# A change to a kernel

A Trainium2 kernel in Tile. Each change is traced through the code before it is run; then its result is given, and at the end why.

## The inputs

From the reference program:

~~~python
D_MODEL = 1024
BATCH = 1
SEQ = 512
DEPTH = 1
GDN_HEADS = 8
GDN_HEAD_DIM = 128
GDN_WIDTH = GDN_HEADS * GDN_HEAD_DIM
SSD_HEADS = 16
SSD_HEAD_DIM = 64
SSD_WIDTH = SSD_HEADS * SSD_HEAD_DIM
SSD_GROUPS = 2
SSD_STATE = 128
BC_WIDTH = SSD_GROUPS * SSD_STATE
MIX_WIDTH = GDN_WIDTH + SSD_WIDTH
CONV_K = 7
CHUNK = 64
N_EXPERTS = 16
EXPERT_FF = 512
EC_FACTOR = 2
EPS = 1e-6
DT_MIN = 1e-3
DT_MAX = 0.1
CONV_CH = 3 * GDN_WIDTH + SSD_WIDTH + 2 * BC_WIDTH
GATE_CH = GDN_WIDTH + SSD_WIDTH
SCALAR_CH = 4 * GDN_HEADS + 2 * SSD_HEADS
PROJ_OUT = CONV_CH + GATE_CH + SCALAR_CH
F32 = jnp.float32
DEPTH_2 = 2
N_META = 16
HEAD_DIM = 64
N_Q_HEADS = 8
N_KV_HEADS = 2
GROUP = N_Q_HEADS // N_KV_HEADS
ATTN_WIDTH = N_Q_HEADS * HEAD_DIM
KV_WIDTH = N_KV_HEADS * HEAD_DIM
WINDOW = 128
BLOCK = 128
CONV_CH_2 = D_MODEL // 2
CONV_WIDTH = 31
N_BUCKETS = 32
MAX_DISTANCE = 128
D_FF = 2816
N_EXPERTS_2 = 8
TOP_K = 2
D_EXPERT = 1408
N_DENSE = (DEPTH_2 + 1) // 2
N_MOE = DEPTH_2 // 2
def setup_inputs(seed=0):
    out = dict(first_inputs(seed))
    for name, value in second_inputs(seed + 1).items():
        if name != "x":
            out[name + "_2"] = value
    return out
def setup_inputs(seed=0):
    import zlib
    import numpy as np
    out = dict(_drawn_inputs(seed))
    spreads = {}
    factors = {'conv_b': 3.436,
     'gdn_norm_w': 4.659,
     'ssd_D': 6.439,
     'ssd_norm_w': 3.305,
     'norm2_w': 3.162,
     'conv_b_2': 7.308,
     'conv_ln_g_2': 8.0,
     'conv_ln_b_2': 8.0,
     'sinks_2': 21.462,
     'rel_bias_2': 3.278}
    for name, (base, spread) in spreads.items():
        noise = np.random.default_rng([zlib.crc32(name.encode()), seed]).standard_normal(out[name].shape)
        drawn = base * np.exp(spread * noise) if base else spread * noise
        out[name] = __import__('jax').numpy.asarray(drawn.astype(out[name].dtype))
    for name, factor in factors.items():
        out[name] = (out[name] * factor).astype(out[name].dtype)
    return out
~~~

## The kernel

This version passes the check below. Parts that the changes do not touch are left out, as marked.

~~~python
import math
from contextlib import ExitStack
import numpy as np
import concourse.bass as bass
import concourse.tile as tile
from concourse import mybir
F32 = mybir.dt.float32
F32R = mybir.dt.float32r
BF16 = mybir.dt.bfloat16
I32 = mybir.dt.int32
U32 = mybir.dt.uint32
AF = mybir.ActivationFunctionType
# ... lines 13 to 15 left out
P = 128
D = 1024
T = 512
NT = 4
KD = 8
# ... lines 21 to 23 left out
LN_EPS = 1e-5
# ... lines 25 to 81 left out
def rsqrt(k, v, n, p=P, col=False):
    nc = k.nc
    y = k.tiny.tile([P, n], F32, name="rs_y")
    q = k.tiny.tile([P, n], F32, name="rs_q")
    t = k.tiny.tile([P, n], I32, name="rs_t")
    nc.vector.tensor_scalar(t[:p], v.bitcast(I32), 1, None, op0=ALU.logical_shift_right)
    nc.vector.tensor_scalar(y[:p].bitcast(I32), t[:p], -1.0, float(0x5F3759DF), op0=ALU.mult, op1=ALU.add)
    if col:
        z = k.tiny.tile([P, n], F32, name="rs_z")
        nc.vector.tensor_scalar_mul(z[:p], v, -0.5)
    for _ in range(3):
        if col:
            nc.vector.scalar_tensor_tensor(q[:p], y[:p], y[:p], z[:p], op0=ALU.mult, op1=ALU.mult)
        else:
            nc.vector.tensor_tensor(q[:p], y[:p], y[:p], op=ALU.mult)
            nc.vector.scalar_tensor_tensor(q[:p], q[:p], -0.5, v, op0=ALU.mult, op1=ALU.mult)
        nc.vector.scalar_tensor_tensor(y[:p], q[:p], 1.5, y[:p], op0=ALU.add, op1=ALU.mult)
    return y[:p]
def split_w(k, raw, kc, w, tag="w"):
# ... lines 101 to 103 left out
    nc.scalar.activation(hi, raw, AF.Copy)
    (nc.gpsimd if k.lo_pool else nc.vector).tensor_tensor(lo, raw, hi.bitcast(F32), op=ALU.subtract)
    return hi, lo
def load_w(k, src):
    kc, w = src.shape[1:]
    raw = k.wp.tile([P, kc, w], F32, name="wraw", tag="wraw", bufs=3)
    k.nc.sync.dma_start(raw, src)
    return split_w(k, raw, kc, w)
def mm3(nc, out, wh, wl, ah, al, kc, ws=slice(None), ts=slice(None), first=True, last=True):
    n = 3 * kc
    j = 0
    for kk in range(kc):
        for w, a in ((wh, ah), (wh, al), (wl, ah)):
# ... lines 117 to 128 left out
def norm1(k, pool, ps):
# ... lines 130 to 134 left out
    with k.tc.tile_pool(name="n1", bufs=4) as tp:
        for c in range(NT):
            xt = tp.tile([P, D], F32, name="xt")
            nc.sync.dma_start(xt, k.i["x"][c * P:(c + 1) * P, :])
            sq = tp.tile([P, D], F32, name="sq", bufs=2)
# ... lines 140 to 142 left out
            nc.vector.tensor_scalar(v, ss, 1.0 / D, EPS, op0=ALU.mult, op1=ALU.add)
            r = rsqrt(k, v, 1)
            nt = tp.tile([P, D], F32, name="nt")
# ... lines 146 to 157 left out
    tag, bufs = k.mm[k.mmi]
    return ps.tile(shape, F32, name=name, tag=tag, bufs=bufs)
def proj_chunk(k, ps, nh, nl, src):
    w = src.shape[2]
    wh, wl = load_w(k, src)
    po = prod_bank(k, ps, [P, T], "po")
    mm3(k.nc, po[:w], wh, wl, nh, nl, KD)
    return po[:w]
def conv_silu(k, pool, po, ch, name, bufs=2, tag=None):
# ... lines 167 to 181 left out
def scal_stage(k, pool, tmp, ps, nh, nl):
# ... lines 183 to 217 left out
    nb = slice(0, 16)
    nc.vector.tensor_scalar(az[:, :, nb], z[:, :, nb], 0.0, None, op0=ALU.is_ge)
    nc.vector.tensor_tensor(az[:, :, nb], az[:, :, nb], e[:, :, nb], op=ALU.max)
    nc.vector.tensor_scalar_add(a[:, :, nb], e[:, :, nb], 1.0)
    nc.vector.reciprocal(a[:, :, nb], a[:, :, nb])
    nc.vector.tensor_tensor(xc, dtc, row(nA), op=ALU.mult)
    nc.vector.tensor_tensor(xc[:, :, nb], az[:, :, nb], a[:, :, nb], op=ALU.mult)
# ... lines 225 to 261 left out
def decay(k, pool, ps, d, r, bufs, want_eg=False, gb=4):
# ... lines 263 to 277 left out
def gdn_front(k, pool, ps, nh, nl, h, out):
# ... lines 279 to 298 left out
    rk = rsqrt(k, sk, NT)
# ... lines 300 to 346 left out
def gdn_pair(k, pool, ps, h0, fr, fill, store):
# ... lines 348 to 456 left out
        be = k.tiny.tile([P, NT], F32, name="be")
# ... lines 458 to 484 left out
        at = {(hi, di): step if di == 0 else NT - 1 - step for hi, di in sys}
# ... lines 486 to 517 left out
    for hi in range(2):
# ... lines 519 to 525 left out
        ro = rsqrt(k, vv, NT)
        on = pool.tile([P, NT, P], F32, name="on", tag="eg", bufs=2)
        nc.vector.tensor_tensor(on, op, bcol(ro, P), op=ALU.mult)
# ... lines 529 to 578 left out
def ssd_gate(k, pool, ps, nh, nl, g, out):
    nc = k.nc
    for half in range(2):
        ws = []
        for kh in range(2):
            raw = k.wp.tile([P, 2, 4, P], F32, name="zraw", tag="wraw", bufs=3)
            nc.sync.dma_start(raw, k.i["w_z"][g, half, kh])
            ws.append(split_w(k, raw.rearrange("p a k f -> p (a k) f"), KD, P))
# ... lines 587 to 602 left out
def ssd_group(k, pool, ps, g, fr, zs, fill, store):
# ... lines 604 to 611 left out
    for f in range(4):
        y = t4(f"y{f}")
        Db = k.D[:, g * 8 + 2 * f:g * 8 + 2 * f + 2]
# ... lines 615 to 629 left out
        py = ps.tile([P, NT, P], F32, name="py", tag="o", bufs=2)
# ... lines 631 to 685 left out
    r = rsqrt(k, vv, NT)
# ... lines 687 to 695 left out
def out_part(k, wk, ps, h, c0, n, hi, lo):
    nc = k.nc
    for f in range(KD):
        wh, wl = load_w(k, k.i["w_out"][f, c0 // 8][:, c0 % 8:c0 % 8 + n])
        po = prod_bank(k, ps, [P, T], "po2")
        j = 0
        for kk in range(n):
            for w, a in ((wh, hi), (wh, lo), (wl, hi)):
# ... lines 704 to 716 left out
    def tile(self, shape, dtype, name, tag=None, bufs=1):
        tag = tag or name
        return (self.b if tag in self.tags else self.a).tile(shape, dtype, name=name, tag=tag, bufs=bufs)
# ... lines 720 to 737 left out
def mixer(k, mixd, nx, open_h):
    nc, tc = k.nc, k.tc
    k.mm, k.mmi = BANKS, 0
    with ExitStack() as st:
# ... lines 742 to 751 left out
        k.D = row_load(k, big, k.i["ssd_D"], "Drow")
        nh, nl = norm1(k, big, ps)
        with tc.tile_pool(name="tp", bufs=1) as tp:
# ... lines 755 to 758 left out
        pool = Split(st.enter_context(tc.tile_pool(name="gdn", bufs=1)),
                     st.enter_context(tc.tile_pool(name="gdn2", bufs=1)),
# ... lines 761 to 768 left out
        with tc.tile_pool(name="gdnb", bufs=1) as k.pb:
# ... lines 770 to 793 left out
        wk = st.enter_context(tc.tile_pool(name="ssx", bufs=1))
# ... lines 795 to 824 left out
        def weights():
            for kk in range(4):
                raw = k.wp.tile([P, 2, 512], F32, name="wraw", tag="wraw", bufs=3)
                nc.sync.dma_start(raw, k.i["w_out_end"][kk])
                for q in range(2):
# ... lines 830 to 832 left out
                    nc.scalar.activation(hi, raw[:, q], AF.Copy)
                    nc.gpsimd.tensor_tensor(lo, raw[:, q], hi.bitcast(F32), op=ALU.subtract)
# ... lines 835 to 871 left out
        for c in range(NT):
            for q in range(2):
                po = ps.tile([P, T], F32, name="po3", tag="g", bufs=4)
                j = 0
                for kk in range(4):
                    wh, wl = wt[kk, q]
                    for a, w in ((hi, wh), (lo, wh), (hi, wl)):
# ... lines 879 to 882 left out
            junk = k.wp.tile([P, D], F32, name="junkr", tag="wlo")
# ... lines 884 to 886 left out
            nc.vector.tensor_scalar(vr, ss, 1.0 / D, EPS, op0=ALU.mult, op1=ALU.add)
            r = rsqrt(k, vr, 1)
# ... lines 889 to 908 left out
        self.slots = [p for p, n in pools for _ in range(n)]
        self.i = 0
    def tile(self):
        p = self.slots[self.i % len(self.slots)]
        self.i += 1
        return p.tile([P, 2048], F32, name="we", bufs=self.slots.count(p))
# ... lines 915 to 924 left out
def expert_choice(k, h1, nx, lg, pool_a, n_a, hm):
# ... lines 926 to 928 left out
    with ExitStack() as st:
# ... lines 930 to 938 left out
        with ExitStack() as s2:
            rp = s2.enter_context(tc.tile_pool(name="ecr", bufs=1))
            wk = s2.enter_context(tc.tile_pool(name="ecrw", bufs=2))
# ... lines 942 to 944 left out
            aff = rp.tile([P, NT, NE], F32, name="aff")
# ... lines 946 to 954 left out
            work = rp.tile([NE, T], F32, name="work")
            nc.vector.tensor_copy(work, pa)
            top = rp.tile([NE, 2, CAP], F32, name="top")
            ti = rp.tile([NE, CAP], U32, name="topi")
# ... lines 959 to 965 left out
            pair = rp.tile([NE, 8], F32, name="pair")
            nc.vector.tensor_reduce(pair, id_[:NE, :NE].rearrange("p (r e) -> p r e", e=2), axis=AX.X, op=ALU.add)
            odd = rp.tile([NE, 2], F32, name="odd")
            nc.vector.tensor_reduce(odd, id_[:NE, :NE].rearrange("p (r e) -> p e r", e=2), axis=AX.X, op=ALU.add)
            spread = rp.tile([NE, 2, 2, CAP], F32, name="spread")
# ... lines 971 to 978 left out
        with ExitStack() as s2:
            yp = s2.enter_context(tc.tile_pool(name="ecy", bufs=1))
            wk = s2.enter_context(tc.tile_pool(name="ecyw", bufs=2))
            ps = s2.enter_context(tc.tile_pool(name="ps4", bufs=1, space=PSUM))
            def gather(r):
                xg = wk.tile([P, D], F32, name="exg", bufs=2)
# ... lines 985 to 989 left out
            for r in range(8):
# ... lines 991 to 1000 left out
                oh = wk.tile([P, T], F32R, name="eoh", bufs=3)
                nc.vector.tensor_scalar(oh, iot, si[:, r:r + 1], None, op0=ALU.is_equal)
# ... lines 1003 to 1034 left out
                ohs.append(oh)
# ... lines 1036 to 1062 left out
def row_stats(k, src, mv):
# ... lines 1064 to 1068 left out
    nc.vector.bn_aggr(mv, stt[:p, :n, :].rearrange("p a b -> p (a b)"))
def norm_scale(k, mv, eps):
    nc = k.nc
    p, c = mv.shape[:2]
    v = k.tiny.tile([P, c], F32, name="nsv")
    nc.vector.tensor_scalar_add(v[:p], mv[:, :, 1], eps)
    r = rsqrt(k, v[:p], c, p)
    m = k.tiny.tile([P, c], F32, name="nsm")
    nc.vector.scalar_tensor_tensor(m[:p], mv[:, :, 0], -1.0, r, op0=ALU.mult, op1=ALU.mult)
    return r, m[:p]
def layer_norm_rows(k, wk, src, dst, g, b, eps, p=P):
# ... lines 1080 to 1084 left out
    mv = k.tiny.tile([P, 2], F32, name="bmv")
    nc.vector.bn_aggr(mv[:p], stt[:p, :n // 512, :].rearrange("p a b -> p (a b)"))
    v = k.tiny.tile([P, 1], F32, name="bv1")
    nc.vector.tensor_scalar_add(v[:p], mv[:p, 1:2], eps)
    r = rsqrt(k, v[:p], 1, p)
    if g is None:
        nc.vector.tensor_scalar(dst, src, mv[:p, 0:1], r, op0=ALU.subtract, op1=ALU.mult)
        return
    t = wk.tile([P, n], F32, name="lnt", bufs=2)
    nc.vector.tensor_scalar(t[:p], src, mv[:p, 0:1], r, op0=ALU.subtract, op1=ALU.mult)
    nc.gpsimd.tensor_tensor(t[:p], t[:p], g[:p], op=ALU.mult)
    nc.vector.tensor_tensor(dst, t[:p], b[:p], op=ALU.add)
class Between:
    def __init__(self, k, pool, n, h1):
        self.k, self.h1 = k, h1
        a, b = (pool.tile([P, 2048], F32, name="we", bufs=n) for _ in range(2))
        self.rows = a[:, :D], a[:, D:], b[:, :D]
        self.junk = b[:, D:]
        for t, n in zip(self.rows, ("final_norm_w", "emb_ln_g_2", "emb_ln_b_2")):
            src = k.i[n]
            k.nc.sync.dma_start(t, bass.AP(tensor=src.tensor, offset=src.offset, ap=[[0, P], [1, D]]))
# ... lines 1106 to 1112 left out
    def chunk(self, c, src):
# ... lines 1114 to 1119 left out
        mv = k.tiny.tile([P, 2], F32, name="bmv")
        row_stats(k, x, mv)
        v = k.tiny.tile([P, 1], F32, name="bv")
        nc.vector.tensor_scalar(v, ss, LN_EPS / D, LN_EPS * EPS, op0=ALU.mult, op1=ALU.add)
        nc.vector.tensor_tensor(v, v, mv[:, 1:2], op=ALU.add)
        s = rsqrt(k, v, 1, P, True)
        nc.vector.scalar_tensor_tensor(x, x, mv[:, 0:1], g, op0=ALU.subtract, op1=ALU.mult)
# ... lines 1127 to 1150 left out
def expand_bias(k, tp, ps, tag, bufs):
# ... lines 1152 to 1155 left out
    oh = tp.tile([33, 640], F32, name="bkt")
    nc.scalar.dma_start(oh, k.i["buckets"])
    ext = tp.tile([NH2, 640], F32, name="ext")
    for c in range(2):
        pe = ps.tile([NH2, 320], F32, name="pe", tag=tag, bufs=bufs)
        nc.tensor.matmul(pe, rel, oh[:, c * 320:(c + 1) * 320], start=True, stop=True)
# ... lines 1162 to 1180 left out
def ln_rows(k, x, g, b, st, pool_add=False):
    nc = k.nc
    p = x.shape[0]
    mv = k.tiny.tile([P, 2], F32, name="lmv")
    nc.vector.bn_aggr(mv[:p], st.rearrange("p a b -> p (a b)"))
    v = k.tiny.tile([P, 1], F32, name="lnv")
    nc.vector.tensor_scalar_add(v[:p], mv[:p, 1:2], LN_EPS)
    r = rsqrt(k, v[:p], 1, p, True)
    nc.vector.scalar_tensor_tensor(x, x, mv[:p, 0:1], g[:p], op0=ALU.subtract, op1=ALU.mult)
# ... lines 1190 to 1205 left out
class RowsOut:
    def __init__(self, k, ps, wo, src, kn, bufs):
        self.k, self.ps, self.wo, self.src, self.kn, self.bufs = k, ps, wo, src, kn, bufs
        self.wt = {}
    def load(self, q, am=None):
        for _ in self.steps(q, am):
            pass
    def steps(self, q, am=None):
# ... lines 1214 to 1217 left out
        for k0 in range(0, kn, 4):
            raws = []
            for ka in range(k0, min(k0 + 4, kn), 2):
                w = min(2, kn - ka)
                raw = k.wp.tile([P, 2, 512], F32, name="wraw", tag="wraw", bufs=3)
                nc.sync.dma_start(raw[:, :w], self.src[ka:ka + w, :, q * 512:(q + 1) * 512].rearrange("k p c -> p k c"))
                for a in range(w):
                    hi = self.wo.tile([P, 512], F32R, name="woh", bufs=self.bufs)
                    lo = self.wo.tile([P, 512], F32R, name="wol", bufs=self.bufs)
                    nc.scalar.activation(hi, raw[:, a], AF.Copy)
                    nc.vector.tensor_tensor(lo, raw[:, a], hi.bitcast(F32), op=ALU.subtract)
                    wt.append((hi, lo))
                    raws.append(raw[:, a])
                yield
            if am is not None:
                for i, raw in enumerate(raws):
                    self.meta_mm(am, k0 + i, raw, k0 == 0, k0 + i + 4 >= kn)
# ... lines 1235 to 1238 left out
    def run(self, ah, al, h, scale, m0=0, am=None, hm=None, wk=None, done=None):
        k, nc, kn, ps = self.k, self.k.nc, self.kn, self.ps
        sts = k.tiny.tile([P, NT + 1, 2, 6], F32, name="rst", bufs=1)
        for q in range(2):
            qs = slice(q * 512, (q + 1) * 512)
            if q not in self.wt:
                self.load(q, am)
            elif am is not None:
                self.pm = ps.tile([P, 512], F32, name="pmeta", tag="t", bufs=2)
                for kk in range(kn):
                    for j in range(2):
                        self.meta_mm(am, kk, self.wt[q][kk][j].bitcast(F32), kk < 4 and j == 0, kk + 4 >= kn and j == 1)
            if am is not None:
                ms = wk.tile([P, 512], F32, name="msum", bufs=1)
                nc.scalar.activation(ms, self.pm, AF.Copy)
                pr = ps.tile([NM, 512], F32, name="pmr", tag="t", bufs=2)
                nc.tensor.matmul(pr, k.c["sel32"], ms, start=True, stop=True)
                nc.vector.scalar_tensor_tensor(hm[:, qs], hm[:, qs], scale, pr, op0=ALU.mult, op1=ALU.add)
                if done:
                    nc.vector.bn_stats(sts[:NM, NT, q, :], hm[:, qs])
                if q and done:
                    done(NT, sts[:NM, NT])
            for c in range(NT):
                po = ps.tile([P, 512], F32, name="pro", tag="d", bufs=2)
                sl = slice(m0 + c * P, m0 + (c + 1) * P)
                j = 0
                for kk in range(kn):
                    wh, wl = self.wt[q][kk]
                    for a, w in ((ah, wh), (al, wh), (ah, wl)):
                        nc.tensor.matmul(po, a[kk][:, sl], w, start=j == 0, stop=j == 3 * kn - 1)
                        j += 1
                hc = h[:, c, qs]
                nc.vector.scalar_tensor_tensor(hc, hc, scale, po, op0=ALU.mult, op1=ALU.add)
                if done:
                    nc.vector.bn_stats(sts[:, c, q, :], hc)
                if q and done:
                    done(c, sts[:, c])
def seg(ap, n):
    return ap.rearrange("p (a b) -> p a b", a=2) if n == L else ap.rearrange("p (a b) -> p a b", a=1)
def lin(k, ps, blocks, ah, al, n, tag="mm", bufs=3, base=0):
# ... lines 1279 to 1283 left out
    nb = len(blocks)
    for bi, (wh, wl) in enumerate(blocks):
        kn = wh.shape[1]
        for a in range(na):
            c0 = base + a * w
            mm3(nc, po[:, a, :w], wh, wl, ah[:, kc:kc + kn], al[:, kc:kc + kn], kn, ts=slice(c0, c0 + w),
                first=bi == 0, last=bi == nb - 1)
# ... lines 1291 to 1294 left out
        self.k, self.wk, self.ps, self.qT, self.kT, self.vt, self.vm, self.oT = k, wk, ps, qT, kT, vt, vm, oT
# ... lines 1296 to 1336 left out
        k, nc, ps, wk = self.k, self.k.nc, self.ps, self.wk
# ... lines 1338 to 1371 left out
        of = os_.rearrange("p h d -> p (h d)")
# ... lines 1373 to 1375 left out
        k, nc, ps, wk, qT, kT, snk = self.k, self.k.nc, self.ps, self.wk, self.qT, self.kT, self.snk
# ... lines 1377 to 1410 left out
        of = os_.rearrange("p h d -> p (h d)")
# ... lines 1412 to 1415 left out
def mix_layer(k, h, hm, hh, hl, layer, finish):
# ... lines 1417 to 1423 left out
    with ExitStack() as st:
# ... lines 1425 to 1432 left out
        slot = lambda nm, shape, tag: ma.tile(shape, F32, name=nm, tag=tag)
# ... lines 1434 to 1485 left out
        at = Attention(k, mb, ps, layer, qT, kT, vt, vm, oT, n, score)
# ... lines 1487 to 1494 left out
        def conv_norm():
            ch = ma.tile([P, 4, n], F32R, name="ch", tag="s0")
            for c0, w in [(m0 + c * P, P) for c in range(NT)] + ([(0, NM)] if m0 else []):
# ... lines 1498 to 1501 left out
                layer_norm_rows(k, mb, pt[:w].rearrange("p f i -> p (f i)"), cn[:w], None, None, LN_EPS, w)
# ... lines 1503 to 1538 left out
        oh = ma.tile([P, 4, n], F32R, name="oh", tag="s1")
        ol = ma.tile([P, 4, n], F32R, name="ol", tag="s2")
        for f in range(4):
            nc.scalar.activation(oh[:, f, :], oT[:, f, :], AF.Copy)
            nc.vector.tensor_tensor(ol[:, f, :], oT[:, f, :], oh[:, f, :].bitcast(F32), op=ALU.subtract)
# ... lines 1544 to 1550 left out
        gb = ma.tile([P, 2, D], F32, name="l1gb", tag="oT")
        for j, nm in enumerate(("ln1_g_2", "ln1_b_2")):
            src = k.i[nm][layer]
            nc.scalar.dma_start(gb[:, j], bass.AP(tensor=src.tensor, offset=src.offset, ap=[[0, P], [1, D]]))
# ... lines 1555 to 1558 left out
        br = {"o": (oh, ol), "c": (ch, cl)}
# ... lines 1560 to 1578 left out
        out.run(mh, ml, h, ALPHA, m0, am, hm, wo, done)
# ... lines 1580 to 1588 left out
def ffn(k, h, hm, hh, hl, finish):
    nc, tc = k.nc, k.tc
    n = L
    with ExitStack() as st:
        pool = st.enter_context(tc.tile_pool(name="ff", bufs=1))
        wk = st.enter_context(tc.tile_pool(name="ffw", bufs=2))
        ps = st.enter_context(tc.tile_pool(name="ps6", bufs=1, space=PSUM))
        g = row_load(k, pool, k.i["ln2_g_2"][0], "l2g")
        b = row_load(k, pool, k.i["ln2_b_2"][0], "l2b")
        am = pool.tile([P, 11, 32], F32, name="fam")
        nc.gpsimd.memset(am, 0.0)
        end = finish(ps)
        late = []
        def done(c, stats):
            ln_rows(k, hm if c == NT else h[:, c, :], g, b, stats)
            late.append(c)
        for half in range(2):
            fh = pool.tile([P, 11, n], F32R, name="fh")
            fl = pool.tile([P, 11, n], F32R, name="fl")
            out = RowsOut(k, ps, pool, k.i["ffn_w_down_2"][half], 11, 11)
            first = out.steps(0)
            for j in range(11):
                c = half * 11 + j
                pg = lin(k, ps, [load_w(k, k.i["ffn_w_gate_2"][c])], hh, hl, n, "mm", 2)
                sg = wk.tile([P, n], F32, name="fsg")
                nc.scalar.activation(seg(sg, n), pg, AF.Silu)
                pu = lin(k, ps, [load_w(k, k.i["ffn_w_up_2"][c])], hh, hl, n, "mm", 2)
                nc.vector.tensor_tensor(seg(sg, n), pu, seg(sg, n), op=ALU.mult)
                nc.gpsimd.tensor_copy(am[:, j, 0:NM], sg[:, 0:NM])
                nc.scalar.activation(fh[:, j, :], sg, AF.Copy)
                nc.vector.tensor_tensor(fl[:, j, :], sg, fh[:, j, :].bitcast(F32), op=ALU.subtract)
                if j > 4:
                    next(first, None)
            out.run([fh[:, j, :] for j in range(11)], [fl[:, j, :] for j in range(11)], h, 1.0 if half else ALPHA, NM, am, hm, wk, done if half else None)
        for c in late:
            end(c)
NE2 = 8
NF2 = 11
class Route:
    def __init__(self, k, pool, dp, h):
        self.k, self.h = k, h
        self.hx = dp.tile([T, D], F32, name="hx")
        self.wr = par_load(k, pool, k.i["router_2"], "mowr")
        self.v8 = pool.tile([P, NT, 8], F32, name="v8")
        self.i8 = pool.tile([P, NT, 8], U32, name="i8")
    def finish(self, ps):
        k, nc, h = self.k, self.k.nc, self.h
        id_ = k.c["ident"]
        def end(c):
            nc.scalar.dma_start(self.hx[c * P:(c + 1) * P, :], h[:, c, :])
            hT = k.wp.tile([P, KD, P], F32, name="mohT", tag="whi")
            for q in range(2):
                pt = tok_T(nc, ps, [h[:, c, (q * 4 + f) * P:(q * 4 + f + 1) * P] for f in range(4)], id_)
                if q:
                    nc.vector.tensor_copy(hT[:, 4:8], pt)
                else:
                    nc.scalar.activation(hT[:, 0:4], pt, AF.Copy)
            pl = ps.tile([NE2, P], F32, name="plr", tag="t", bufs=2)
            for f in range(KD):
                nc.tensor.matmul(pl, self.wr[:, f, :], hT[:, f, :], start=f == 0, stop=f == KD - 1)
            lgT = k.tiny.tile([NE2, P], F32, name="lgT2", bufs=1)
            nc.vector.tensor_copy(lgT, pl)
            lg = ps.tile([P, NE2], F32, name="lg2", tag="t", bufs=2)
            nc.tensor.transpose(lg, lgT, id_[:NE2, :NE2])
            nc.vector.max(self.v8[:, c, :], lg)
            nc.vector.max_index(self.i8[:, c, :], self.v8[:, c, :], lg)
        return end
def moe(k, h, out, rt):
    nc, tc = k.nc, k.tc
    id_ = k.c["ident"]
    with ExitStack() as st:
        rp = st.enter_context(tc.tile_pool(name="mor", bufs=3))
        kp = st.enter_context(tc.tile_pool(name="mok", bufs=1))
        wp = st.enter_context(tc.tile_pool(name="mow", bufs=2))
        wk = st.enter_context(tc.tile_pool(name="mowk", bufs=2))
        dp = st.enter_context(tc.tile_pool(name="mod", bufs=1, space=bass.MemoryType.DRAM))
        ps = st.enter_context(tc.tile_pool(name="ps7", bufs=1, space=PSUM))
        Y = dp.tile([2 * T + 2 * P, D], F32, name="Ymoe")
        hx, v8, i8 = rt.hx, rt.v8, rt.i8
        g = row_load(k, kp, k.i["ln2_g_2"][1], "mog")
        b = row_load(k, kp, k.i["ln2_b_2"][1], "mob")
        iob = kp.tile([P, 256], F32, name="iob")
        nc.gpsimd.iota(iob, pattern=[[1, 256]], base=0, channel_multiplier=0, allow_small_or_imprecise_dtypes=True)
        ids = kp.tile([P, NT, NE2, 4], BF16, name="ids")
        idf = kp.tile([P, NT, 2], F32, name="idf")
        row = kp.tile([P, 2], F32, name="mrow")
        nc.gpsimd.iota(row, pattern=[[P, 2]], base=2 * T, channel_multiplier=1, allow_small_or_imprecise_dtypes=True)
        nc.gpsimd.iota(idf[:, :, 0], pattern=[[0, NT]], base=0, channel_multiplier=1, allow_small_or_imprecise_dtypes=True)
        nc.gpsimd.iota(idf[:, :, 1], pattern=[[P, NT]], base=0, channel_multiplier=0, allow_small_or_imprecise_dtypes=True)
        nc.vector.tensor_copy(ids[:, :, :, 0:2], idf[:, :, None, :].to_broadcast([P, NT, NE2, 2]))
        nc.gpsimd.memset(ids[:, :, :, 3:4], 1.0)
        def fetch(e, j):
            raw = rp.tile([P, KD, 2 * P], F32, name="mraw")
            nc.sync.dma_start(raw, k.i["moe_gu"][e, j])
            rawd = rp.tile([P, D], F32, name="mrawd")
            nc.sync.dma_start(rawd, k.i["moe_d"][e, j])
            return raw, rawd
        ahead_w = [fetch(0, 0)]
        hs = []
        for c in range(NT):
            tag, bufs = ("mxg", 3) if c < 3 else ("mxg2", 1)
            hs.append(wk.tile([P, 2, D], F32R, name="mhs", tag=tag, bufs=bufs))
            nc.scalar.activation(hs[c][:, 0], h[:, c], AF.Copy)
            nc.gpsimd.tensor_tensor(hs[c][:, 1], h[:, c], hs[c][:, 0].bitcast(F32), op=ALU.subtract)
        ej = kp.tile([P, 2, NT], F32, name="ej")
        nc.vector.tensor_copy(ej.rearrange("p j c -> p c j"), i8[:, :, 0:2])
        m = kp.tile([P, 2, NT, NE2], F32, name="mj")
        for j in range(2):
            nc.vector.tensor_tensor(m[:, j], k.c["iota"][:, None, 0:NE2].to_broadcast([P, NT, NE2]),
                                    bcol(ej[:, j, :], NE2), op=ALU.is_equal)
        sel = kp.tile([P, NT, NE2], F32, name="mosel")
        nc.vector.tensor_tensor(sel, m[:, 0], m[:, 1], op=ALU.add)
        nc.vector.tensor_scalar_mul(ids[:, :, :, 2:3], m[:, 1, :, :, None], float(T))
        before = kp.tile([P, NT + 1, NE2], F32, name="before")
        nc.vector.memset(before[:, 0, :], 0.0)
        for c in range(NT):
            nc.vector.tensor_tensor(before[:, c + 1, :], before[:, c, :], sel[:, c, :], op=ALU.add)
        pp = ps.tile([P, NT + 1, NE2], F32, name="ppm", tag="t", bufs=2)
        nc.tensor.matmul(pp, k.c["ones"], before, start=True, stop=False)
        nc.tensor.matmul(pp[:, 0:NT, :], k.c["trif"], sel, start=False, stop=True)
        cnt = kp.tile([1, NE2], I32, name="cnt")
        nc.vector.tensor_copy(cnt, pp[0:1, NT, :])
        key = kp.tile([P, NT, NE2], F32, name="key")
        nc.vector.tensor_tensor(key, pp[:, 0:NT, :], sel, op=ALU.mult)
        nc.vector.tensor_scalar_add(key, key, -1.0)
        def indices(e, b0, idx):
            oh = wk.tile([P, NT, 2 * P], BF16, name="moh")
            kk = key[:, :, e]
            if b0:
                kb = k.tiny.tile([P, NT], F32, name="kb")
                nc.vector.tensor_scalar_add(kb, kk, -float(b0 * P))
                kk = kb
            nc.vector.tensor_tensor(oh, iob[:, None, :].to_broadcast([P, NT, 2 * P]), bcol(kk, 2 * P), op=ALU.is_equal)
            pi = ps.tile([P, 2, 4], F32, name="pidx", tag="t", bufs=2)
            for bb in range(2):
                for c in range(NT):
                    nc.tensor.matmul(pi[:, bb, :], oh[:, c, bb * P:(bb + 1) * P], ids[:, c, e, :],
                                     start=c == 0, stop=c == NT - 1)
            fi = k.tiny.tile([P, 2, 2], F32, name="fidx")
            nc.vector.tensor_reduce(fi[:, :, 0], pi[:, :, 0:2], axis=AX.X, op=ALU.add)
            nc.vector.tensor_reduce(fi[:, :, 1], pi[:, :, 0:3], axis=AX.X, op=ALU.add)
            pad = k.tiny.tile([P, 2], F32, name="ipad")
            nc.vector.tensor_scalar(pad, pi[:, :, 3], 0.0, None, op0=ALU.is_equal)
            nc.vector.tensor_tensor(pad, pad, row, op=ALU.mult)
            nc.vector.tensor_tensor(fi[:, :, 1], fi[:, :, 1], pad, op=ALU.add)
            nc.vector.tensor_copy(idx, fi)
        def idx_tile(name):
            return kp.tile([P, 2, 2], U32, name=name)
        def x_rows(tag="mxg", bufs=3):
            return wk.tile([P, 2, D], F32, name="mxg", tag=tag, bufs=bufs)
        def gather(idx, xg):
            for bb in range(2):
                nc.gpsimd.indirect_dma_start(out=xg[:, bb, :], out_offset=None, in_=hx,
                                             in_offset=bass.IndirectOffsetOnAxis(ap=idx[:, bb, 0:1], axis=0))
        def features(x, xg, nb):
            xh, xl = x
            for q in range(2):
                for bb in range(nb):
                    pt = tok_T(nc, ps, [xg[:, bb, (q * 4 + f) * P:(q * 4 + f + 1) * P] for f in range(4)], id_)
                    dst = (slice(None), slice(q * 4, q * 4 + 4), slice(bb * P, (bb + 1) * P))
                    nc.scalar.activation(xh[dst], pt, AF.Copy)
                    nc.vector.tensor_tensor(xl[dst], pt, xh[dst].bitcast(F32), op=ALU.subtract)
        def x_tiles():
            return [wk.tile([P, KD, 2 * P], F32R, name=n, bufs=2) for n in ("mxh", "mxl")]
        def load(raw, rawd):
            wh = wp.tile([P, KD, 2 * P], F32R, name="mwh")
            wl = wp.tile([P, KD, 2 * P], F32R, name="mwl")
            for q in range(2):
                qs = slice(q * 4, q * 4 + 4)
                nc.scalar.activation(wh[:, qs], raw[:, qs], AF.Copy)
                nc.vector.tensor_tensor(wl[:, qs], raw[:, qs], wh[:, qs].bitcast(F32), op=ALU.subtract)
            dh = wp.tile([P, D], F32R, name="mdh")
            dl = wp.tile([P, D], F32R, name="mdl")
            nc.scalar.activation(dh, rawd, AF.Copy)
            nc.gpsimd.tensor_tensor(dl, rawd, dh.bitcast(F32), op=ALU.subtract)
            return wh, wl, dh, dl
        def run(e, idx, x, nb, ahead={}, early=()):
            n = nb * P
            xh, xl = x
            py = [ps.tile([P, 2, 512], F32, name="py2", tag="y", bufs=2) for _ in range(nb)]
            def down(j, hh, hl, dh, dl):
                for bb in range(nb):
                    sl = slice(bb * P, (bb + 1) * P)
                    for q in range(2):
                        qs = slice(q * 512, (q + 1) * 512)
                        for i, (a, w) in enumerate(((hh, dh), (hh, dl), (hl, dh))):
                            nc.tensor.matmul(py[bb][:, q, :], a[:, sl], w[:, qs], start=j == 0 and i == 0,
                                             stop=j == NF2 - 1 and i == 2)
            late = None
            for j in range(NF2):
                wh, wl, dh, dl = load(*(early[j] if j < len(early) else fetch(e, j)))
                hh = wk.tile([P, 2 * P], F32R, name="mhh")
                hl = wk.tile([P, 2 * P], F32R, name="mhl")
                hg = wk.tile([P, 2 * P], F32, name="mhg")
                if nb == 2:
                    pg = ps.tile([P, 2, 2 * P], F32, name="pgm", tag="gu", bufs=2)
                    for gu in range(2):
                        gs = slice(gu * P, (gu + 1) * P)
                        i = 0
                        for w, a in ((wh, xh), (wh, xl), (wl, xh)):
                            for f in range(KD):
                                pe = nc.tensor.matmul(pg[:, gu, :], w[:, f, gs], a[:, f, :], start=i == 0, stop=i == 3 * KD - 1)
                                i += 1
                    nc.scalar.activation(hg, pg[:, 0, :], AF.Silu)
                    nc.vector.tensor_tensor(hg, hg, pg[:, 1, :], op=ALU.mult)
                    src = hg
                else:
                    pg = ps.tile([P, 2 * P], F32, name="pgm", tag="gu", bufs=2)
                    i = 0
                    for a, w in ((xh, wh), (xl, wh), (xh, wl)):
                        for f in range(KD):
                            pe = nc.tensor.matmul(pg, a[:, f, 0:P], w[:, f, :], start=i == 0, stop=i == 3 * KD - 1)
                            i += 1
                    nc.scalar.activation(hg[:, 0:P], pg[:, 0:P], AF.Silu)
                    nc.vector.tensor_tensor(hg[:, 0:P], hg[:, 0:P], pg[:, P:], op=ALU.mult)
                if late is not None:
                    down(*late)
                if nb == 1:
                    src = ps.tile([P, P], F32, name="pth", tag="t", bufs=2)
                    nc.tensor.transpose(src, hg[:, 0:P], id_)
                act = nc.scalar.activation(hh[:, :n], src[:, :n], AF.Copy)
                dve = nc.vector.tensor_tensor(hl[:, :n], src[:, :n], hh[:, :n].bitcast(F32), op=ALU.subtract)
                late = j, hh, hl, dh, dl
                if j in ahead:
                    with tc.issue_after(pe.ins), tc.issue_after(act.ins), tc.issue_after(dve.ins):
                        ahead[j]()
            down(*late)
            for bb in range(nb):
                ys = wk.tile([P, D], F32, name="mys")
                nc.scalar.activation(ys[:, 0:512], py[bb][:, 0, :], AF.Copy)
                nc.vector.tensor_copy(ys[:, 512:], py[bb][:, 1, :])
                put = nc.gpsimd.indirect_dma_start(
                    out=Y, out_offset=bass.IndirectOffsetOnAxis(ap=idx[:, bb, 1:2], axis=0), in_=ys, in_offset=None)
                if bb:
                    tc.declare_no_dep(put.ins, first.ins, reason="rows of other slots")
                first = put
        x = x_tiles()
        oh = wk.tile([P, NT, 2 * P], F32R, name="mohf", bufs=1)
        nc.vector.tensor_tensor(oh, iob[:, None, :].to_broadcast([P, NT, 2 * P]), bcol(key[:, :, 0], 2 * P), op=ALU.is_equal)
        for f in range(KD):
            pt = ps.tile([P, 2, 2 * P], F32, name="pxg", tag="t", bufs=2)
            for part in range(2):
                for c in range(NT):
                    nc.tensor.matmul(pt[:, part], hs[c][:, part, f * P:(f + 1) * P], oh[:, c], start=c == 0, stop=c == NT - 1)
            nc.scalar.activation(x[0][:, f], pt[:, 0], AF.Copy)
            nc.vector.tensor_copy(x[1][:, f], pt[:, 1])
        idx = [idx_tile(f"idx{e}") for e in range(NE2)]
        gj = kp.tile([P, 2, NT], F32, name="gj")
        ed = kp.tile([P, NT], F32, name="ed")
        nc.vector.tensor_tensor(ed, v8[:, :, 1], v8[:, :, 0], op=ALU.subtract)
        nc.scalar.activation(ed, ed, AF.Exp)
        nc.vector.tensor_scalar_add(gj[:, 0, :], ed, 1.0)
        nc.vector.reciprocal(gj[:, 0, :], gj[:, 0, :])
        nc.vector.tensor_mul(gj[:, 1, :], ed, gj[:, 0, :])
        cnts = [nc.values_load(cnt[0:1, e:e + 1], min_val=0, max_val=T,
                               skip_runtime_bounds_check_because="a count of at most T tokens") for e in range(NE2)]
        xg = {1: x_rows()}
        for e in range(NE2):
            xn, ahead = None, {}
            if e + 1 < NE2:
                xn = x_tiles()
            if e + 2 < NE2:
                xg[e + 2] = x_rows()
                if e:
                    gather(idx[e + 2], xg[e + 2])
            def one_step():
                indices(1, 0, idx[1])
                gather(idx[1], xg[1])
            def half_way(e=e, xn=xn):
                features(xn, xg[e + 1], 2)
                if e == 0:
                    indices(2, 0, idx[2])
                    gather(idx[2], xg[2])
                    indices(0, 0, idx[0])
                    for c in range(NT):
                        nc.gpsimd.tensor_scalar(h[:, c, :], h[:, c, :], ALPHA, None, op0=ALU.mult)
                if e + 3 < NE2:
                    indices(e + 3, 0, idx[e + 3])
            if e == 0:
                ahead[0] = one_step
            if e + 1 < NE2:
                ahead[NF2 // 2] = half_way
            args = ahead, ahead_w if e == 0 else ()
            with tc.If(cnts[e] > P) as one:
                with tc.If(cnts[e] > 2 * P) as two:
                    run(e, idx[e], x, 2, *args)
                    more, xm = idx_tile(f"idxm{e}"), x_rows("mxg2", 1)
                    indices(e, 2, more)
                    gather(more, xm)
                    features(x, xm, 2)
                    run(e, more, x, 2)
                with two.Else():
                    run(e, idx[e], x, 2, *args)
            with one.Else():
                run(e, idx[e], x, 1, *args)
            x = xn
        mv = kp.tile([P, NT, 2], F32, name="momv")
        for c in range(NT):
            hc = h[:, c, :]
            yg = wk.tile([P, 2, D], F32, name="mxg", bufs=3)
            for j, eng in ((0, nc.scalar), (1, nc.sync)):
                eng.dma_start(yg[:, j, :], Y[j * T + c * P:j * T + (c + 1) * P, :])
            for j in range(2):
                nc.vector.scalar_tensor_tensor(hc, yg[:, j, :], gj[:, j, c:c + 1], hc, op0=ALU.mult, op1=ALU.add)
            row_stats(k, hc, mv[:, c, :])
            r, nmr = norm_scale(k, mv[:, c:c + 1, :], LN_EPS)
            if c in (0, 2):
                nc.scalar.activation(hc, hc, AF.Identity, bias=nmr, scale=r)
                nc.gpsimd.tensor_tensor(hc, hc, g, op=ALU.mult)
                nc.vector.tensor_tensor(hc, hc, b, op=ALU.add)
            else:
                nc.vector.scalar_tensor_tensor(hc, hc, mv[:, c, 0:1], g, op0=ALU.subtract, op1=ALU.mult)
                nc.vector.scalar_tensor_tensor(hc, hc, r, b, op0=ALU.mult, op1=ALU.add)
            nc.sync.dma_start(out[0, c * P:(c + 1) * P, :], hc)
def chunk_w(w, kc=None):
    K, F = w.shape
    return np.ascontiguousarray(w.reshape(K // P, P, F // P, P).transpose(2, 1, 0, 3))
def cols(v):
    return np.ascontiguousarray(v.reshape(-1, P).T)
def layout(a):
    o = {"consts": BASE, "consts_mix": MIX}
    w = a["w_in"][0]
    o["x"] = a["x"][0]
    o["w_in"] = chunk_w(w[:, :5632])
    o["w_scal"] = np.ascontiguousarray(w[:, 6656:].reshape(KD, P, 64).transpose(1, 0, 2))
    o["w_z"] = np.ascontiguousarray(chunk_w(w[:, 5632:6656]).reshape(2, 2, 2, P, 2, 4, P).transpose(0, 1, 4, 3, 2, 5, 6))
    o["norm1_w"] = cols(a["norm1_w"][0])
    o["conv_w"] = np.ascontiguousarray(a["conv_w"][0].reshape(7, 36, P).transpose(2, 1, 0))
    o["conv_b"] = cols(a["conv_b"][0])
    o["gdn_norm_w"] = a["gdn_norm_w"][0].reshape(P, 1)
    o["ssd_norm_w"] = cols(a["ssd_norm_w"][0])
    o["ssd_D"] = a["ssd_D"][0]
    o["w_out"] = np.ascontiguousarray(chunk_w(a["w_out"][0]).reshape(KD, P, 2, KD, P).transpose(0, 2, 1, 3, 4))
    o["w_out_end"] = a["w_out"][0, 12 * P:].reshape(4, P, 2, 512)
    o["norm2_w"] = a["norm2_w"][0]
    o["w_router"] = np.ascontiguousarray(a["w_router"][0].reshape(KD, P, 16).transpose(1, 0, 2))
    for n in ("w_gate", "w_up"):
        o[n] = np.ascontiguousarray(a[n][0].reshape(16, 2, 4, P, 512).transpose(0, 1, 3, 2, 4)).reshape(16, 2, P, 2048)
    o["w_down"] = np.ascontiguousarray(a["w_down"][0].reshape(16, 2, 2, P, D).transpose(0, 1, 3, 2, 4)).reshape(16, 2, P, 2048)
    o["final_norm_w"] = a["final_norm_w"]
    for n in ("emb_ln_g_2", "emb_ln_b_2", "meta_tokens_2"):
        o[n] = a[n]
    o["buckets"] = BUCKETS
    o["rel_bias_2"] = a["rel_bias_2"]
    o["sinks_2"] = a["sinks_2"]
    w = a["w_in_2"]
    o["w_in_2"] = np.stack([chunk_w(w[i]) for i in range(2)])
    kk = w[:, :, 512:640].reshape(2, D, 2, 64)
    o["w_k_2"] = np.stack([np.stack([chunk_w(np.concatenate([kk[i, :, j]] * 2, 1))[0] for j in range(2)])
                           for i in range(2)])
    for n in ("w_attn_proj_2", "w_conv_proj_2"):
        o[n] = np.stack([chunk_w(a[n][i]) for i in range(2)])
    o["w_out_rows_2"] = a["w_out_2"].reshape(2, KD, P, D)
    o["conv_dw_2"] = np.ascontiguousarray(a["conv_dw_2"].reshape(2, 31, 4, P).transpose(0, 3, 2, 1))
    for n in ("conv_b_2", "conv_ln_g_2", "conv_ln_b_2"):
        o[n] = np.stack([cols(a[n][i]) for i in range(2)])
    for n in ("ln1_g_2", "ln1_b_2", "ln2_g_2", "ln2_b_2"):
        o[n] = a[n]
    for n in ("ffn_w_gate_2", "ffn_w_up_2"):
        o[n] = chunk_w(a[n][0])
    o["ffn_w_down_2"] = a["ffn_w_down_2"][0].reshape(2, 11, P, D)
    o["router_2"] = np.ascontiguousarray(a["router_2"][0].reshape(KD, P, NE2).transpose(1, 0, 2))
    gu = np.stack([a[n][0].reshape(NE2, KD, P, NF2, P) for n in ("moe_w_gate_2", "moe_w_up_2")], 4)
    o["moe_gu"] = np.ascontiguousarray(gu.transpose(0, 3, 2, 1, 4, 5)).reshape(NE2, NF2, P, KD, 2 * P)
    o["moe_d"] = a["moe_w_down_2"][0].reshape(NE2, NF2, P, D)
    for n in ("gdn_dt_bias", "ssd_dt_bias", "gdn_A_log", "ssd_A_log"):
        o[n] = a[n][0].reshape(-1, 1)
    return o
def body(tc, ins, out):
    k = Ctx()
    k.tc, k.nc, k.i = tc, tc.nc, ins
    pool = lambda st, name, **kw: st.enter_context(tc.tile_pool(name=name, **{"bufs": 1, **kw}))
    with ExitStack() as st:
        setup(k, st)
        dp = pool(st, "dp", space=bass.MemoryType.DRAM)
        mixd = dp.tile([8, P, T], F32, name="mixd")
        nx = dp.tile([T, D], F32, name="nx")
        k.dext = dp.tile([NH2, P, 640], F32, name="dext")
        ec = ExitStack()
        def open_h():
            h = pool(st, "hp", side="right").tile([P, NT, D], F32, name="h")
            k.rt = Route(k, pool(st, "rt", side="right"), dp, h)
            k.hm = pool(st, "hmp", side="right").tile([NM, D], F32, name="hm")
            return h, pool(ec, "lgp", side="right").tile([P, NT, 16], F32, name="lg")
        with ExitStack() as s1:
            k.tiny = pool(s1, "tiny", bufs=3)
            k.wp = pool(s1, "wp", bufs=2)
            h, lg = mixer(k, mixd, nx, open_h)
        with ec:
            k.tiny = pool(ec, "tiny2", bufs=3)
            expert_choice(k, h, nx, lg, pool(ec, "ecwa", side="right"), 7, k.hm)
        rt, hm = k.rt, k.hm
        k.tiny = pool(st, "tiny3", bufs=3)
        with ExitStack() as s1:
# ... lines 1983 to 1987 left out
            with tc.tile_pool(name="psf", bufs=1, space=PSUM) as ps:
# ... lines 1989 to 1991 left out
            new = halves()
            mix_layer(k, h, hm, hh, hl, 0, to_features(k, h, hm, *new))
            hh, hl = new
            new = halves()
            ffn(k, h, hm, hh, hl, to_features(k, h, hm, *new))
            hh, hl = new
            mix_layer(k, h, hm, hh, hl, 1, rt.finish)
        moe(k, h, out, rt)
def kernel(**inputs):
# ... lines 2001 to 2008 left out
    out = nc.dram_tensor("out_0_dram", (1, T, D), F32, kind="ExternalOutput").ap()
# ... lines 2010 to 2013 left out
~~~

## The check

Each version is built for the chip and then run in the instruction-level simulator with its race detector on. The run must end, and the outputs must be finite and agree with the reference within bounds. A version can fail by a data race, a semaphore race, a deadlock, NaN or inf, wrong values, a read of memory that it has not written, or a refusal by the build. The simulator fills memory that was never written with NaN and refuses most reads of bytes that still belong to an earlier tile. Tile gives a tile its slot at its first write; tiles of one tag take their slots in the order in which the code first writes them, while other ready work may be reordered; a deadlock over slots is found when the kernel is built. The race detector takes semaphore waits and drains, with what follows from them, as order. Queue order serves between TensorE's matmuls and transposes, except in the row-tile case below; on another engine it does not order a compute instruction's write after an earlier compute instruction's read, whatever the distance. It also counts as data races, when nothing orders them, two engines on one PSUM bank and 32-partition quadrant, reads included; two matmuls from different row tiles of one tiling mode into one bank and quadrant; and two Pool instructions in which different Q7 cores both read or both write the same 16 partitions, the cores being counted from each operand's start partition. A wait on an engine's compute instruction covers its earlier compute instructions. Most reads of SBUF or PSUM bytes last written under another tensor's name are refused, padding included.

## Change 1, to the kernel above

~~~diff
--- before.py
+++ after.py
@@ -1677,16 +1677,18 @@
         nc.gpsimd.iota(idf[:, :, 1], pattern=[[P, NT]], base=0, channel_multiplier=0, allow_small_or_imprecise_dtypes=True)
         nc.vector.tensor_copy(ids[:, :, :, 0:2], idf[:, :, None, :].to_broadcast([P, NT, NE2, 2]))
         nc.gpsimd.memset(ids[:, :, :, 3:4], 1.0)
-        def fetch(e, j):
-            raw = rp.tile([P, KD, 2 * P], F32, name="mraw")
+        def raw_tiles(tag, bufs):
+            return (rp.tile([P, KD, 2 * P], F32, name="mraw", tag="raw" + tag, bufs=bufs),
+                    rp.tile([P, D], F32, name="mrawd", tag="rawd" + tag, bufs=bufs))
+        def fetch(e, j, tiles=None):
+            raw, rawd = tiles or raw_tiles("", 3)
             nc.sync.dma_start(raw, k.i["moe_gu"][e, j])
-            rawd = rp.tile([P, D], F32, name="mrawd")
             nc.sync.dma_start(rawd, k.i["moe_d"][e, j])
             return raw, rawd
-        ahead_w = [fetch(0, 0)]
+        start = fetch(0, 0, raw_tiles("0", 1))
         hs = []
         for c in range(NT):
-            tag, bufs = ("mxg", 3) if c < 3 else ("mxg2", 1)
+            tag, bufs = (("mxg", 2), ("mxg", 2), ("mxg2", 1), ("mxh", 2))[c]
             hs.append(wk.tile([P, 2, D], F32R, name="mhs", tag=tag, bufs=bufs))
             nc.scalar.activation(hs[c][:, 0], h[:, c], AF.Copy)
             nc.gpsimd.tensor_tensor(hs[c][:, 1], h[:, c], hs[c][:, 0].bitcast(F32), op=ALU.subtract)
@@ -1712,7 +1714,7 @@
         nc.vector.tensor_tensor(key, pp[:, 0:NT, :], sel, op=ALU.mult)
         nc.vector.tensor_scalar_add(key, key, -1.0)
         def indices(e, b0, idx):
-            oh = wk.tile([P, NT, 2 * P], BF16, name="moh")
+            oh = wk.tile([P, NT, 2 * P], BF16, name="moh", bufs=1)
             kk = key[:, :, e]
             if b0:
                 kb = k.tiny.tile([P, NT], F32, name="kb")
@@ -1734,7 +1736,7 @@
             nc.vector.tensor_copy(idx, fi)
         def idx_tile(name):
             return kp.tile([P, 2, 2], U32, name=name)
-        def x_rows(tag="mxg", bufs=3):
+        def x_rows(tag="mxg", bufs=2):
             return wk.tile([P, 2, D], F32, name="mxg", tag=tag, bufs=bufs)
         def gather(idx, xg):
             for bb in range(2):
@@ -1762,7 +1764,7 @@
             nc.scalar.activation(dh, rawd, AF.Copy)
             nc.gpsimd.tensor_tensor(dl, rawd, dh.bitcast(F32), op=ALU.subtract)
             return wh, wl, dh, dl
-        def run(e, idx, x, nb, ahead={}, early=()):
+        def run(e, idx, x, nb, ahead={}, first_w=None):
             n = nb * P
             xh, xl = x
             py = [ps.tile([P, 2, 512], F32, name="py2", tag="y", bufs=2) for _ in range(nb)]
@@ -1776,7 +1778,7 @@
                                              stop=j == NF2 - 1 and i == 2)
             late = None
             for j in range(NF2):
-                wh, wl, dh, dl = load(*(early[j] if j < len(early) else fetch(e, j)))
+                wh, wl, dh, dl = load(*(first_w if j == 0 and first_w else fetch(e, j)))
                 hh = wk.tile([P, 2 * P], F32R, name="mhh")
                 hl = wk.tile([P, 2 * P], F32R, name="mhl")
                 hg = wk.tile([P, 2 * P], F32, name="mhg")
@@ -1866,9 +1868,12 @@
                     indices(e + 3, 0, idx[e + 3])
             if e == 0:
                 ahead[0] = one_step
+            new = raw_tiles("0", 1) if e + 1 < NE2 else None
+            if new:
+                ahead[8] = lambda e=e, new=new: fetch(e + 1, 0, new)
             if e + 1 < NE2:
                 ahead[NF2 // 2] = half_way
-            args = ahead, ahead_w if e == 0 else ()
+            args = ahead, start
             with tc.If(cnts[e] > P) as one:
                 with tc.If(cnts[e] > 2 * P) as two:
                     run(e, idx[e], x, 2, *args)
@@ -1881,11 +1886,11 @@
                     run(e, idx[e], x, 2, *args)
             with one.Else():
                 run(e, idx[e], x, 1, *args)
-            x = xn
+            x, start = xn, new
         mv = kp.tile([P, NT, 2], F32, name="momv")
         for c in range(NT):
             hc = h[:, c, :]
-            yg = wk.tile([P, 2, D], F32, name="mxg", bufs=3)
+            yg = wk.tile([P, 2, D], F32, name="mxg", bufs=2)
             for j, eng in ((0, nc.scalar), (1, nc.sync)):
                 eng.dma_start(yg[:, j, :], Y[j * T + c * P:j * T + (c + 1) * P, :])
             for j in range(2):
~~~

### Trace

1. The hunks in order:
   - `raw_tiles(tag, bufs)` makes `mraw` and `mrawd` in pool `mor` under tags `raw`/`rawd` (3 slots) or `raw0`/`rawd0` (1 slot). `fetch` takes optional ready tiles, and `start` replaces `ahead_w`.
   - The four `hs` tiles move to tags `mxg`, `mxg`, `mxg2`, `mxh`.
   - `moh` goes from two slots to one.
   - `x_rows` goes from three `mxg` slots to two.
   - `run` takes `first_w` in place of `early`, and `load` picks it at j = 0.
   - In the expert loop, `new` is a pair of tag `raw0`/`rawd0`, filled by `ahead[8]`, and `x, start = xn, new` passes it on.
   - `yg` uses two `mxg` slots.

2. Space per partition. `mraw` is 8 x 256 x 4 = 8192 bytes and `mrawd` is 1024 x 4 = 4096, so the `0` tags add 12288. One `mxg` slot fewer frees 2 x 1024 x 4 = 8192, and one `moh` slot fewer frees 4 x 256 x 2 = 2048. The net growth is 2048 bytes. Several allocations in the outer pools are left out, so the total cannot be formed. The growth is small.

3. `hs[3]` under `mxh`: its shape [P, 2, 1024] in F32R is 8192 bytes, the same as `mxh` [P, 8, 256]. `hs[3]` takes one slot and the first `x[0]` the other. Both are live during the `pxg` matmuls, which read `hs[c][:, part, ...]` and feed `x[0][:, f]`. The next `mxh` tile is `xn[0]` of e = 0, first written in `half_way` inside the If. The last reader of `hs[3]` is a `pxg` matmul before that If, so its slot is free by then. From there `x` and `xn` alternate over two slots. This closes.

4. `mxg` with two slots:
   - `hs[0]` and `hs[1]` fill both, and their readers end with the `pxg` matmuls.
   - e = 0: `one_step` writes `xg[1]`, and `half_way` reads it in `features`, then writes `xg[2]`. Two tiles are live, on two slots, in every branch.
   - e = 1: `gather(idx[3], xg[3])` stands before the If and needs the slot of `xg[1]`, whose readers all lie in the If of e = 0. `idx[3]` was written by `indices(e + 3, ...)` there.
   - e = 5: `xg[7]` replaces `xg[5]`, which e = 4 read.
   - The tail's four `yg` tiles rotate after all of these.
   
   No tile here needs a slot whose holder is read later. This closes.

5. `moh` with one slot: each `indices` call writes `oh`, its matmuls read it, and the next call takes a new tile. In `half_way` at e = 0 the three or four calls run in sequence, and no `oh` is read after the next one's first write. `mxg2` holds `hs[2]`, then `xm` only in the branch for more than 2P rows. `hs[2]` is finished before the If. Both close.

6. Which instructions touch the `raw0` tiles at e = 0? `start = fetch(0, 0, raw_tiles("0", 1))` writes the first pair by DMA, before the loop. `args = ahead, start` is then passed to three traced calls of `run`: in the `two` block, in `two.Else()` and in `one.Else()`. Each calls `load(*(first_w if j == 0 and first_w else fetch(e, j)))` and so reads `start` at j = 0. The extra `run(e, more, x, 2)` has `first_w=None` and `ahead={}` and touches neither pair.

7. The second pair, `new = raw_tiles("0", 1)`, is only named before the If. Its first write is `ahead[8]`, which `run` calls at j = 8. Tracing order over the raw0 slot is therefore:
   - block `two`: read `start` at j = 0, write `new` at j = 8;
   - block `two.Else`: read `start` at j = 0, write `new` at j = 8;
   - block `one.Else`: read `start` at j = 0, write `new` at j = 8.
   
   At run time only one block executes, and within it j = 0 comes before j = 8, so the data flow on the chip looks sound.

8. Does the slot accounting see it that way? `new` gets its slot at its first write, which is at j = 8 of block `two`. The tag has one slot, held by `start`. A tile's release depends on all its accessors, and those of `start` include the `load` reads in `two.Else` and `one.Else`. These blocks follow `two` in the code, and an If block is scheduled as a discrete unit, so their instructions cannot be brought forward into `two`. The write of `new` in `two` waits for a release that stands after reads in the Else blocks, and those blocks come only after `two` is finished. That is a cycle over one slot. It is met at e = 0, on the `mraw` tile and equally on `mrawd`.

9. Could another printed pattern show that a slot passes from one tile to the next across branches? Before the change, `ahead_w` was likewise read at j = 0 of all three blocks, but tag `mraw` had three slots. One could stay held while later fetches rotated over the other two. `x` and `xn` are both accessed in all three blocks on two slots, and `xg[1]` with `xg[2]` also have two. `xm` on its one-slot tag occurs in a single block, and its predecessor's accesses end before the If. In none of these does a tile first written in an early block need the only slot of a tile read in a later block. The suspicion is not closed; the new tag is the only place with that shape.

10. Remaining places:
    - In `run`, the ordinary fetches j = 1 to 10 use tag `raw` with three slots, and each tile is read by its own `load`.
    - `lambda e=e, new=new` binds its values at definition, so `fetch(e + 1, 0, new)` names the right expert.
    - For e = 7, `new` is None and there is no `ahead[8]`, so nothing is left unread.
    - `issue_after` adds edges only on the engines of `pe`, `act` and `dve`, while the two DMAs are on SP. No edge ties them.
    - The DMA operands keep the shapes they had.
    - `new` is written in every branch of e before the reads in e + 1, since all three `run` calls get `args`. No unwritten read arises.

11. Weighing: space grows by only 2 KiB, and the `mxg`, `mxh` and `moh` rotations close. The one-slot tags `raw0` and `rawd0` need `new` written in block `two` while `start` still has readers in both Else blocks. That does not depend on timing and would be found when the kernel is built. The remaining doubt is whether the builder frees a tile per branch, which the printed code does not show. The forecast is a deadlock over the `raw0` slot at e = 0.

Verdict before the run: it deadlocks (chance of passing: 17 in 100).

### Result

The version deadlocked.

~~~text
DeadlockException: Deadlock detected!
Tile mraw_20289 (needed by I-21137, InstDMACopy from kernel.py::1685) is waiting for a slot of tag 'raw0' of pool 'mor' (bufs=1); all of that tag's slots are held by mraw_20084.
Tile mrawd_20290 (needed by I-21138, InstDMACopy from kernel.py::1686) is waiting for a slot of tag 'rawd0' of pool 'mor' (bufs=1); all of that tag's slots are held by mrawd_20085.
If the tiles on a line above must be live at the same time, raise bufs= for their tag or give some of them another tag.
  line 2015, in kernel: with tile.TileContext(nc) as tc:
~~~

## Trying a fix

Step 8 found it: `mraw_20289` and `mrawd_20290` are `new` at e = 0, while `mraw_20084` and `mrawd_20085` are `start`, holding the single `raw0` and `rawd0` slots. A repair must avoid that handover; refilling `start` itself does so without more space.

~~~diff
--- before.py
+++ after.py
@@ -1869,5 +1869,5 @@
             if e == 0:
                 ahead[0] = one_step
-            new = raw_tiles("0", 1) if e + 1 < NE2 else None
+            new = start if e + 1 < NE2 else None
             if new:
                 ahead[8] = lambda e=e, new=new: fetch(e + 1, 0, new)
~~~

One pair now serves all experts, so neither one-slot tag sees a second tile and no release is awaited inside an If. In each branch the DMA at j = 8 waits for the reads at j = 0. Space stays as in the change. The risk is dependencies across branches on a rewritten tile, but `features(x, xm, 2)` already rewrites `x` in one branch before the Else traces its reads. A pass is likely. Chance of passing: 82 in 100.

The patched version passed the check.

The patched version passed, which bears out the handover of the one slot as the fault; it was not run on a chip. The patch cures it and keeps the prefetch at j = 8. `raw_tiles("0", 1)` is now called once, and the change's separate pair per expert is given up: each refill reuses the pair that j = 0 read. The printed code shows no other place to mend.

## Why change 1 failed

The language's rules decide the case: a tile is released only after all its accessors, and an `If` block is scheduled as a unit. A write inside one block therefore cannot wait for a release that follows reads in a later `Else`. Before the change, tag `mraw` had three slots, so one could stay held by `ahead_w` while the other two rotated.

On a chip. The build stops while the instructions are being ordered, so no program exists and nothing reaches a chip.

The trace in hindsight. The forecast before the first run was right, and for the right cause. Step 8 decided it, with the block order set out in step 7.

Two small counts are inexact rather than false. Step 5 says of `half_way` at e = 0 "the three or four calls"; there are exactly three, `indices(2, 0, idx[2])`, `indices(0, 0, idx[0])` and `indices(e + 3, 0, idx[e + 3])`, the fourth being in `one_step`. Step 10 says "the ordinary fetches j = 1 to 10"; `run(e, more, x, 2)` has `first_w=None` and also fetches at j = 0. Neither touches the finding.

The result settles step 11's doubt, a guess about the builder: the tile was not freed branch by branch. The patched version avoids the question, since the tile that is refilled is the one that already holds the slot.

To carry over. When a change first writes a tile inside an `If` block, one thing to check is whether every slot of its tag is held by a tile that is still accessed after that block, be it in a sibling `Else` or after the whole `If`: only one branch runs, but a release waits for the accessors in all of them. A one-slot tag meets this with a single such tile.
